# A change to a kernel

A Trainium2 kernel in Tile. Each change is traced through the code before it is run; then its result is given, and at the end why.

## The inputs

From the reference program:

~~~python
D_MODEL = 1024
BATCH = 1
SEQ = 256
DEPTH = 2
GRID_W = 64
CTX_LEN = 256
ATTN_HEADS = 4
ATTN_HEAD_DIM = 64
ATTN_V_DIM = 2 * ATTN_HEAD_DIM
ATTN_WIDTH = ATTN_HEADS * ATTN_V_DIM
QK_WIDTH = ATTN_HEADS * 2 * ATTN_HEAD_DIM
POOL_WINDOWS = (2, 4, 8, 16)
POOL_WIDTH = D_MODEL // 4
POOL_GROUP = POOL_WIDTH // len(POOL_WINDOWS)
CONV_WIDTH = D_MODEL // 4
CONV_KERNEL = 31
CONV_PAD = CONV_KERNEL // 2
MIX_WIDTH = ATTN_WIDTH + POOL_WIDTH + CONV_WIDTH
IN_WIDTH = 2 * QK_WIDTH + ATTN_WIDTH + POOL_WIDTH + 2 * CONV_WIDTH
SPLITS = (QK_WIDTH, 2 * QK_WIDTH, 2 * QK_WIDTH + ATTN_WIDTH,
          2 * QK_WIDTH + ATTN_WIDTH + POOL_WIDTH,
          2 * QK_WIDTH + ATTN_WIDTH + POOL_WIDTH + CONV_WIDTH)
FFN_HIDDEN = ((8 * D_MODEL + 3 * 256 - 1) // (3 * 256)) * 256
ROPE_THETA = 10000.0
EPS = 1e-6
BLOCK_Q = 128
HEAD_DIM = 64
MLA_HEADS = D_MODEL // 2 // HEAD_DIM
MLA_NOPE = 64
MLA_ROPE = 32
MLA_QK = MLA_NOPE + MLA_ROPE
MLA_V = HEAD_DIM
Q_BLOCK = 128
def setup_inputs(seed=0):
    out = dict(first_inputs(seed))
    for name, value in second_inputs(seed + 1).items():
        if name != "x":
            out[name + "_2"] = value
    return out
def setup_inputs(seed=0):
    import zlib
    import numpy as np
    out = dict(_drawn_inputs(seed))
    spreads = {}
    factors = {'norm1_g': 6.968,
     'q_norm_g': 8.0,
     'k_norm_g': 8.0,
     'lambda_q1': 4.4,
     'lambda_k1': 7.047,
     'subln_g': 7.154,
     'pool_scale': 8.0,
     'conv_dw_b': 8.0,
     'conv_ln_g': 8.0,
     'conv_ln_b': 8.0,
     'norm2_g': 5.604,
     'attn_norm_2': 6.51,
     'g_cq_2': 8.0,
     'g_ckv_2': 8.0,
     'g_mla_q_2': 8.0,
     'g_mla_k_2': 8.0,
     'g_dil_q_2': 8.0,
     'g_dil_k_2': 8.0,
     'ffn_norm_2': 2.938,
     'conv_b_2': 6.028,
     'lambda_q2': 8.0}
    for name, (base, spread) in spreads.items():
        noise = np.random.default_rng([zlib.crc32(name.encode()), seed]).standard_normal(out[name].shape)
        drawn = base * np.exp(spread * noise) if base else spread * noise
        out[name] = __import__('jax').numpy.asarray(drawn.astype(out[name].dtype))
    for name, factor in factors.items():
        out[name] = (out[name] * factor).astype(out[name].dtype)
    return out
~~~

## The kernel

This version passes the check below. Parts that the changes do not touch are left out, as marked.

~~~python
import math
from contextlib import ExitStack, nullcontext
import numpy as np
import concourse.bass as bass
import concourse.tile as tile
from concourse import mybir
F32 = mybir.dt.float32
F32R = mybir.dt.float32r
BF16 = mybir.dt.bfloat16
I32 = mybir.dt.int32
AF = mybir.ActivationFunctionType
ALU = mybir.AluOpType
AX = mybir.AxisListType
PSUM = mybir.MemoryType.PSUM if hasattr(mybir, "MemoryType") else bass.MemoryType.PSUM
DRAM = bass.MemoryType.DRAM
P = 128
D = 1024
KD = D // P
SEQ = 256
DEPTH = 2
GRID_W = 64
H1, HD = 4, 64
FF = 2816
NF = FF // P
EPS = 1e-6
CONV_K = 31
CPAD = CONV_K // 2
MH, MQK, MNOPE, MROPE = 8, 96, 64, 32
QL, KVL = 384, 256
DH = 8
THETA = 10000.0
MAGIC = float(0x5F3759DF)
RND = float(1.5 * 2 ** 23)
NEG = -1.0e30
LAG = 2
TAPS = 1.4
C_ID, C_COS, C_SIN, C_INVF, C_SELC, C_SELB, NCONST = 0, 128, 256, 384, 400, 402, 402 + 256
def _bucket(rel):
    nb, n = 16, np.abs(rel)
    max_exact = nb // 2
    large = max_exact + (
        np.log(np.maximum(n, 1).astype(np.float32) / np.float32(max_exact)) / np.float32(math.log(1024 / max_exact))
        * np.float32(nb - max_exact)
    ).astype(np.int32)
    large = np.minimum(large, nb - 1)
    return (rel > 0).astype(np.int32) * nb + np.where(n < max_exact, n, large)
# ... lines 47 to 81 left out
class _Kernel:
    def __init__(self, ctx, tc, io, out):
# ... lines 84 to 87 left out
        pool = lambda name, bufs, **kw: ctx.enter_context(tc.tile_pool(name=name, bufs=bufs, **kw))
# ... lines 89 to 104 left out
    def nm(self, s):
        self.n += 1
        return f"{s}{self.n}"
    def A8(self, shape, dt=F32):
        return self.big.tile(shape, dt, tag="A8", name=self.nm("a8_"))
    def S4(self, shape, dt=F32):
        return self.s4.tile(shape, dt, tag="S4", name=self.nm("s4_"))
    def S2(self, shape, dt=F32):
        return self.s2.tile(shape, dt, tag="S2", name=self.nm("s2_"))
    def sm(self, n, dt=F32):
        assert n <= 32
        t = self.small.tile([P, 32], dt, tag="sm", name=self.nm("sm_"))
        return t[:, :n]
    def bank(self, pool="aux"):
        return getattr(self, pool).tile([P, 512], F32, tag=pool, name=self.nm(f"{pool}_"))
    def dma(self, dst, src):
        last = self.last
        with self.tc.issue_after(last) if last is not None else nullcontext():
            i = self.nc.sync.dma_start(dst, src)
        self.last = getattr(i, "ins", i)
    def mm(self, o, lhsT, rhs, start=True, stop=True):
        self.nc.tensor.matmul(o, lhsT, rhs, start=start, stop=stop)
    def rstd(self, ss, n, inv_d):
        g = self.nc.gpsimd
        v, y = self.sm(n), self.sm(n)
        g.tensor_scalar(v, ss, float(inv_d), EPS, op0=ALU.mult, op1=ALU.add)
        g.tensor_tensor(y, v, self.mhalf[:, :n], op=ALU.pow)
        return y
    def rstd8(self, ss, n, inv_d, extra=1.0):
        v_ = self.nc.vector
        v, y, a = self.sm(n), self.sm(n), self.sm(n)
        v_.tensor_scalar(v, ss, float(inv_d), EPS, op0=ALU.mult, op1=ALU.add)
        v_.tensor_scalar(y.bitcast(I32), v.bitcast(I32), -0.5, MAGIC, op0=ALU.mult, op1=ALU.add)
        for it in range(3):
            v_.scalar_tensor_tensor(a, y, -0.5, y, op0=ALU.mult, op1=ALU.mult)
            v_.tensor_mul(a, a, v)
            v_.scalar_tensor_tensor(y, a, 1.5, y, op0=ALU.add, op1=ALU.mult)
        if extra != 1.0:
            v_.tensor_scalar(y, y, float(extra), None, op0=ALU.mult)
        return y
    def pop(self, n=1):
        for _ in range(min(n, len(self.later))):
            self.later.pop(0)()
    def flush(self):
        self.pop(len(self.later))
    def load(self, view, a, b):
        n = a * b
        raw = self.wraw.tile([P, 1024], F32, tag="raw", name=self.nm("raw_"))
        self.dma(raw[:, :n].rearrange("p (a b) -> p a b", a=a), view)
        return raw
    def piece(self, view, a, b):
        nc = self.nc
        n = a * b
        raw = self.load(view, a, b)
        hl = self.whl.tile([P, 2, 1024], F32R, tag="hl", name=self.nm("hl_"))
        nc.scalar.copy(hl[:, 0, :n], raw[:, :n])
        nc.vector.tensor_sub(hl[:, 1, :n], raw[:, :n], hl[:, 0, :n].bitcast(F32))
        hi = hl[:, 0, :n].rearrange("p (a b) -> p a b", a=a)
        lo = hl[:, 1, :n].rearrange("p (a b) -> p a b", a=a)
        return hi, lo
    def wview(self, w, k0, nk, c0, c1):
        return w[k0 * P:(k0 + nk) * P, c0:c1].rearrange("(k p) c -> p k c", p=P)
    def dense(self, stat, nk, w, c0, c1, toks, evac, splits=None, kpp=None, early=False):
        n = c1 - c0
        splits = splits or [(0, n)]
        kpp = kpp or max(1, 1024 // n)
        banks = {(t, j): self.bank("acc") for t in toks for j in range(len(splits))}
        for k0 in range(0, nk, kpp):
            kn = min(kpp, nk - k0)
            hi, lo = self.piece(self.wview(w, k0, kn, c0, c1), kn, n)
            for t in toks:
                for kk in range(kn):
                    k = k0 + kk
                    for j, (s0, s1) in enumerate(splits):
                        o = banks[t, j][:, :s1 - s0]
                        self.mm(o, stat(0, k, t), hi[:, kk, s0:s1], start=(k == 0), stop=False)
                        self.mm(o, stat(0, k, t), lo[:, kk, s0:s1], start=False, stop=False)
                        self.mm(o, stat(1, k, t), hi[:, kk, s0:s1], start=False, stop=(k == nk - 1))
                if early and k0 == 0:
                    self.flush()
                if k0 + kn == nk:
                    for j, (s0, s1) in enumerate(splits):
                        evac(t, j, banks[t, j][:, :s1 - s0])
            if k0 + kn < nk:
                self.pop(-(-len(self.later) * kpp // (nk - k0 - kn)))
            yield
    def transpose4(self, srcs, rows=P):
        b = self.bank()
        for j, s in enumerate(srcs):
            self.nc.tensor.transpose(b[:rows, j * P:(j + 1) * P], s, self.ident)
        return b[:rows, :len(srcs) * P].rearrange("p (j t) -> p j t", t=P)
    def setup(self):
        nc, io = self.nc, self.io
        km = self.cst.tile([P, NCONST], F32, tag="km", name="km")
# ... lines 199 to 208 left out
        self.mean_w = self.cst.tile([P, P], F32, tag="mean_w", name="mean_w")
        nc.gpsimd.memset(self.mean_w, 1.0 / 256.0)
        self.mean_c = self.mean_w[:, 0:1]
        self.ones = self.cst.tile([P, P], F32, tag="ones", name="ones")
        nc.gpsimd.memset(self.ones, 1.0)
        self.mhalf = self.cst.tile([P, 32], F32, tag="mhalf", name="mhalf")
# ... lines 215 to 222 left out
        self.cs = self.cst.tile([P, KD, 4], F32R, tag="cs", name="cs")
        self.csf = self.cst.tile([P, KD, 2], F32, tag="csf", name="csf")
# ... lines 225 to 228 left out
    def columns(self, items, tag):
        nc = self.nc
        n = max(r + ap.shape[0] for r, ap, _ in items)
        rows = self.setp.tile([n, P], F32, tag=f"rows{tag[:3]}", name=self.nm("rows"))
# ... lines 233 to 236 left out
        def turn():
            b = self.bank()
            nc.tensor.transpose(b[:, :n], rows, self.ident[:n, :n])
            cols = self.lay.tile([P, n], F32, tag=tag, name=self.nm(tag))
            nc.vector.tensor_copy(cols, b[:, :n])
            return cols
        return turn
    def ada_bias(self, l, part, dst):
        self.dma(dst, self.io["b_mod"][l:l + 1, part * D:(part + 1) * D].partition_broadcast(P))
# ... lines 246 to 275 left out
    def ada_sums(self, l, part, streams):
        accs = {s: self.S4([P, D]) for s in streams}
        for k in range(KD):
            raw = self.load(self.wview(self.io["w_mod"][l], k, 1, part * D, (part + 1) * D), 1, D)
            for s in streams:
                c = self.csf[:, k, s:s + 1]
                if k == 0:
                    self.nc.vector.tensor_scalar(accs[s], raw, c, None, op0=ALU.mult)
                else:
                    self.nc.vector.scalar_tensor_tensor(accs[s], raw, c, accs[s], op0=ALU.mult, op1=ALU.add)
            yield
        self._accs = accs
    def rows_to_cols(self, dst, bcol):
        rows, sel = self._rows
        for n in range(2):
            b = self.bank()
            for j in range(4):
                self.mm(b[:, 2 * j:2 * j + 2], rows[n][:, j * P:(j + 1) * P], sel)
            self.nc.vector.tensor_tensor(
                dst[:, 4 * n:4 * n + 4, :], b[:, 0:8].rearrange("p (k s) -> p k s", s=2),
                bcol[:, 4 * n:4 * n + 4].unsqueeze(2).to_broadcast([P, 4, 2]), op=ALU.add)
    def sums_to_cols(self, dst, bcol):
        for s, acc in self._accs.items():
            b = self.bank()
            for j in range(KD):
                self.mm(b[:, j:j + 1], acc[:, j * P:(j + 1) * P], self.ones[:, 0:1])
            self.nc.vector.tensor_add(dst[:, :, s], b[:, 0:KD], bcol)
    def rows_to_gates(self, gates):
        rows, _ = self._rows
        for n in range(2):
            for s, g in enumerate(gates):
                b = self.bank()
                self.mm(b, self.selb[s], rows[n])
                self.nc.vector.tensor_add(g[:, n * 512:(n + 1) * 512], g[:, n * 512:(n + 1) * 512], b)
    def sums_to_gates(self, gates):
        for s, acc in self._accs.items():
            for n in range(2):
                b = self.bank()
                self.mm(b, self.ones, acc[:, n * 512:(n + 1) * 512])
                self.nc.vector.tensor_add(
                    gates[s][:, n * 512:(n + 1) * 512], gates[s][:, n * 512:(n + 1) * 512], b)
    def gate(self, l, part, slot):
        g = self.gatep.tile([P, D], F32, tag=f"gate{slot}", name=self.nm("gate"), bufs=1)
        self.ada_bias(l, part, g)
        return g
    def mean_square(self, x, keep=False):
        ss, v, y = self.sm(2), self.sm(1), self.sm(1)
        if keep:
            y = self.lay.tile([P, 1], F32, tag=self.nm("rs"), name=self.nm("rs"))
        g = self.nc.gpsimd
        for h in range(2):
            junk = self.junkp.tile([P, 512], BF16, tag="junk", name=self.nm("jk"))
            self.nc.scalar.activation(
                junk, x[:, h * 512:(h + 1) * 512], AF.Square, scale=D ** -0.5, accum_out=ss[:, h:h + 1])
        g.tensor_scalar(v, ss[:, 0:1], ss[:, 1:2], EPS, op0=ALU.add, op1=ALU.add)
        g.tensor_tensor(y, v, self.mhalf[:, :1], op=ALU.pow)
        return y
    def parts(self, T):
        if T > 256:
            return [self.A8([P, 4, T], F32R) for _ in range(2)]
        t = self.A8([P, 2, 4, T], F32R)
        return [t[:, 0], t[:, 1]]
    def norm_out(self, T):
        if T <= 256:
            ts = [self.A8([P, 2, 4, T], F32R) for _ in range(2)]
            return [[t[:, 0], t[:, 1]] for t in ts]
        return [[self.A8([P, 4, T], F32R) for _ in range(2)] for _ in range(2)]
    def norm_front(self, x):
        xs, r = self.S4([P, D]), self.mean_square(x)
        for h in range(2):
            cs = slice(h * 512, (h + 1) * 512)
            self.nc.vector.tensor_scalar(xs[:, cs], x[:, cs], r, None, op0=ALU.mult)
        return xs
# ... lines 349 to 371 left out
    def norm_T(self, res, toks, G, S, out, scaled=True):
        for t in toks:
            self.norm_back(self.norm_front(res(t)) if scaled else res(t), t, G, S, out)
    def norm_step(self, res, G, S, out):
        def done(t):
            xs = self.norm_front(res(t))
            self.later.append(lambda: self.norm_back(xs, t, G, S, out))
        return done
    def ffn_pair(self, hT, T, w, fp, act, split=False):
# ... lines 381 to 388 left out
        def products(dst, h, hi, lo, c0, c1):
            for j in range(2):
                o = dst[j][:, c0:c1]
                for kk in range(4):
                    wh, wl = hi[:, kk, j * P:(j + 1) * P], lo[:, kk, j * P:(j + 1) * P]
                    self.mm(o, wh, hT[0][h][:, kk, c0:c1], start=(h == 0 and kk == 0), stop=False)
                    self.mm(o, wh, hT[1][h][:, kk, c0:c1], start=False, stop=False)
                    self.mm(o, wl, hT[0][h][:, kk, c0:c1], start=False, stop=(h == 1 and kk == 3))
        held = []
        for dst, off in ((g, 0), (u, FF)):
            for h in range(2):
                c0 = off + fp * 256
                hi, lo = self.piece(self.wview(w, 4 * h, 4, c0, c0 + 256), 4, 256)
                if split:
                    products(dst, h, hi, lo, 0, 256)
                    held.append((dst, h, hi, lo))
                    self.flush()
                else:
                    products(dst, h, hi, lo, 0, T)
# ... lines 408 to 413 left out
    def glu(self, T):
        nc = self.nc
        def act(f, g, u, hi, lo):
            th = self.S2([P, T])
            nc.scalar.activation(th, g, AF.Tanh, scale=0.5)
            nc.vector.scalar_tensor_tensor(th, th, 1.0, g, op0=ALU.add, op1=ALU.mult)
            nc.vector.scalar_tensor_tensor(th, th, 0.5, u, op0=ALU.mult, op1=ALU.mult)
            nc.scalar.copy(hi, th)
            nc.vector.tensor_sub(lo, th, hi.bitcast(F32))
        return act
# ... lines 424 to 441 left out
    def ffn_narrow(self, hT, w1, w2, act, evac, done=None):
        acc = [[self.bank("acc") for _ in range(2)] for _ in range(2)]
        def second(fps, hids):
# ... lines 445 to 448 left out
            for t in range(2):
                for n in range(2):
# ... lines 451 to 457 left out
                    if fps[-1] == NF // 2 - 1:
                        evac(t, n, acc[t][n])
                        self.flush()
                if done is not None and fps[-1] == NF // 2 - 1:
                    done(t)
        hids, last = {}, NF // 2 - 1
        for fp in range(NF // 2):
            yield from self.ffn_pair(hT, 256, w1, fp, act)
            hids[fp] = self._hid
            if 0 < fp < last:
# ... lines 468 to 472 left out
    def ffn_wide(self, hT, w1, w2, act, evac, done):
        def second(acc, fps, hids, n, first, last):
            ps = [self.piece(self.wview(w2, 2 * fp, 2, n * 512, (n + 1) * 512), 2, 512) for fp in fps]
            for t in range(4):
# ... lines 477 to 484 left out
                if last:
                    evac(t, n, acc[t])
                    self.flush()
                    if n == 1 and fps[-1] == NF // 2 - 1:
                        done(t)
        for fps in (range(0, 6), range(6, 11)):
            hids, prev = {}, None
            acc = [self.bank("acc") for _ in range(4)]
            for fp in fps:
                yield from self.ffn_pair(hT, 512, w1, fp, act, split=(fp == 0))
                hids[fp] = self._hid
                if prev is not None:
# ... lines 497 to 508 left out
    def setup1(self, l):
# ... lines 510 to 528 left out
        lay = lambda shape, tag: self.lay.tile(
            shape, F32, tag=tag if len(shape) == 4 and shape[1] == 2 or tag == "poolw" else f"{tag}{l}", name=f"{tag}{l}")
        gb = self.setp.tile([P, 6, HD], F32, tag="gb", name=self.nm("gb"))
# ... lines 532 to 538 left out
        S = _Space()
# ... lines 540 to 565 left out
    def modulation(self, S, l, which, gname):
        lay = lambda tag: self.lay.tile([P, 2, KD], F32, tag=f"{tag}{l}{which}", name=f"{tag}{l}{which}")
        G, Sv = lay("G"), lay("S")
        for s in range(2):
            self.nc.vector.scalar_tensor_tensor(
                G[:, s, :], S.mod[:, 2 * which + 1, :, s], 1.0, S.cols[:, S.at[gname]:S.at[gname] + KD],
                op0=ALU.add, op1=ALU.mult)
            self.nc.vector.tensor_copy(Sv[:, s, :], S.mod[:, 2 * which, :, s])
        return (lambda t: G[:, t // 2, :]), (lambda t: Sv[:, t // 2, :])
    def start(self):
# ... lines 576 to 584 left out
        G = self.lay.tile([P, 2, KD], F32, tag="G00", name="G00")
        Sv = self.lay.tile([P, 2, KD], F32, tag="S00", name="S00")
# ... lines 587 to 614 left out
        def turn():
            for t in range(4):
                x = res[t // 2][:, t % 2, :]
                nc.vector.tensor_scalar(x, x, self.mean_square(x), None, op0=ALU.mult)
                for h in range(2):
                    b = self.transpose4([x[:, (4 * h + j) * P:(4 * h + j + 1) * P] for j in range(4)])
                    dst = xT[h][:, :, t * P:(t + 1) * P]
                    if h == 0:
                        nc.vector.tensor_copy(dst, b)
                    else:
                        nc.scalar.copy(dst, b)
# ... lines 626 to 645 left out
        S = self.setup1(0)
# ... lines 647 to 656 left out
    def qk_chunk(self, S, which, stat, w_in, toks, dstT, rq, gname):
# ... lines 658 to 661 left out
        def evac(t, j, b):
            nc.scalar.copy(s[:, t, :], b)
            sq = self.S2([P, 512])
            nc.scalar.activation(sq, b, AF.Square)
            nc.vector.tensor_reduce(ssq[:, t * 8:(t + 1) * 8], sq.rearrange("p (g d) -> p g d", d=HD), AX.X, ALU.add)
        def rope(t):
            sv = s[:, t, :].rearrange("p (g d) -> p g d", d=HD)
            tmp = self.S2([P, 8, HD])
            s4 = sv.rearrange("p g (i e) -> p g i e", e=2)
            t4 = tmp.rearrange("p g (i e) -> p g i e", e=2)
            B4 = S.ropeB[:, which, t, :].rearrange("p (i e) -> p i e", e=2)
            for e in range(2):
                nc.vector.tensor_mul(
                    t4[:, :, :, e], s4[:, :, :, 1 - e], B4[:, :, e].unsqueeze(1).to_broadcast([P, 8, 32]))
            nc.vector.tensor_mul(sv, sv, S.ropeA[:, which, t, :].unsqueeze(1).to_broadcast([P, 8, HD]))
            nc.vector.tensor_add(sv, sv, tmp)
        def finish(t):
            if t < 2:
                rope(t)
            if which == 1:
                sv = s[:, t, :].rearrange("p (g d) -> p g d", d=HD)
                nc.vector.tensor_mul(
                    sv, sv, self.rk[:, t * 8:(t + 1) * 8].unsqueeze(2).to_broadcast([P, 8, HD]))
        def turn(t):
            b2 = self.transpose4([s[:, t, j * P:(j + 1) * P] for j in range(4)])
            d = dstT[:, :, t * P:(t + 1) * P]
            if t < 2:
                nc.scalar.copy(d, b2)
            else:
                nc.scalar.activation(d, b2, AF.Identity, scale=S.col(gname))
        c0 = which * 512
        yield from self.dense(stat, KD, w_in, c0, c0 + 512, toks, evac)
        r = self.rstd8(ssq[:, :8 * nt], 8 * nt, 1.0 / HD, HD ** -0.5 if which == 0 else 1.0)
        if which == 0:
# ... lines 696 to 701 left out
    def out_proj(self, mstat, w, T, evac, done, first=4):
        k1, k2 = first, 4 - first
        nt = T // P
        toks = range(nt)
        def mms(o, t, k, hi, lo, start, stop):
            self.mm(o, mstat(0, k, t), hi, start=start, stop=False)
            self.mm(o, mstat(0, k, t), lo, start=False, stop=False)
            self.mm(o, mstat(1, k, t), hi, start=False, stop=stop)
        if nt == 2:
            acc = [[self.bank("acc") for _ in range(2)] for _ in toks]
            cs = [slice(0, 512), slice(512, 1024)]
            for k in range(k1, k1 + 4):
                hi, lo = self.piece(self.wview(w, k, 1, 0, D), 1, D)
                for t in toks:
                    for n in range(2):
                        mms(acc[t][n], t, k, hi[:, 0, cs[n]], lo[:, 0, cs[n]], k == k1, False)
                yield
            ps = [self.piece(self.wview(w, k, 1, 0, D), 1, D) for k in range(k2, k2 + 4)]
            for t in toks:
                for n in range(2):
                    for k in range(4):
                        mms(acc[t][n], t, k2 + k, ps[k][0][:, 0, cs[n]], ps[k][1][:, 0, cs[n]], False, k == 3)
                    evac(t, n, acc[t][n])
                self.flush()
                done(t)
            return
        for n in range(2):
            acc = [self.bank("acc") for _ in toks]
            load = lambda k: self.piece(self.wview(w, k, 2, n * 512, (n + 1) * 512), 2, 512)
            if n == 0:
                for k0 in (k1, k1 + 2):
                    hi, lo = load(k0)
                    for t in toks:
                        for j in range(2):
                            mms(acc[t], t, k0 + j, hi[:, j, :], lo[:, j, :], k0 + j == k1, False)
                    yield
            ks = (k2, k2 + 2) if n == 0 else (k1, k1 + 2, k2, k2 + 2)
            ps = [load(k0) for k0 in ks]
            for t in toks:
                for i, k0 in enumerate(ks):
                    for j in range(2):
                        mms(acc[t], t, k0 + j, ps[i][0][:, j, :], ps[i][1][:, j, :],
                            n == 1 and i == 0 and j == 0, i == len(ks) - 1 and j == 1)
                evac(t, n, acc[t])
                self.flush()
                if n == 1:
                    done(t)
    def layer1(self, l, S, xin, hT):
# ... lines 750 to 753 left out
        TQ = len(q_toks) * P
# ... lines 755 to 758 left out
        if l > 0:
            conv = self.conv_proj(hT, w_in, TQ, len(streams))
            next(conv)
            self.flush()
            for _ in conv:
                pass
# ... lines 765 to 769 left out
        rq = self.lay.tile([P, 4, 8], F32, tag=f"rq{l}", name=f"rq{l}")
        def main():
            yield from self.qk_chunk(S, 0, stat, w_in, q_toks, qT, rq, "q_norm_g")
            yield from self.qk_chunk(S, 1, stat, w_in, kv_toks, kT, rq, "k_norm_g")
            yield from self.pool_mix(S, stat, w_in, q_toks, band, mB)
            v.append(self.A8([P, 4, 512]))
            yield from self.dense(
                stat, KD, w_in, 1024, 1536, kv_toks, lambda t, j, b: nc.scalar.copy(v[0][:, t, :], b))
        v = []
        self.weave(main(), self.conv_mix(S, TQ, len(streams), mB), TAPS)
        self.flush()
        v = v[0]
        mA = self.parts(TQ)
        mstat = lambda hl, k, t: (mA if k < 4 else mB)[hl][:, k % 4, t * P:(t + 1) * P]
        res = {}
        def add(gts):
            def evac(t, n, b):
                cs = slice(n * 512, (n + 1) * 512)
                tmp = self.S2([P, 512])
                nc.vector.tensor_mul(tmp, b, gts[t // 2][:, cs])
                r = res[t // 2][:, t % 2, cs]
                nc.vector.tensor_add(r, r, tmp)
            return evac
        hT2 = None
        if not last:
            gates = [self.gate(l, 2, s) for s in streams]
            def side():
                yield from self.ada_rows_parts(l, 2)
                self.rows_to_gates(gates)
                for p, d in ((3, 2), (4, 3)):
                    yield from self.ada_rows_parts(l, p)
                    self.rows_to_cols(S.mod[:, d], S.part(p))
            rf = lambda t: res[t // 2][:, t % 2, :]
            out = self.out_proj(mstat, io["w_out"][l], TQ, add(gates), lambda t: done(t))
            def side_all():
                yield from side()
                for _ in range(2):
                    next(out)
                    yield
# ... lines 809 to 817 left out
            def side2():
# ... lines 819 to 822 left out
                nxt.append(self.setup1(l + 1))
                yield from self.ada_sums(l, 5, streams)
                self.sums_to_gates(g2)
                nx = nxt[0]
                nx.rest()
                yield from self.setup2()
                self.gate_next = self.gate(l + 1, 2, 2)
                for p, d, st in ((0, 0, [0, 1]), (1, 1, [0, 1]), (3, 2, [0]), (4, 3, [0])):
                    yield from self.ada_sums(l + 1, p, st)
                    self.sums_to_cols(nx.mod[:, d], nx.part(p))
                yield from self.ada_sums(l + 1, 2, [0])
                self.sums_to_gates([self.gate_next])
            end = {}
            def done_ffn(t):
                if t == 0:
                    end["hT"] = self.norm_out(512)
                    end["step"] = self.norm_step(rf, *self.modulation(nxt[0], l + 1, 0, "n1"), end["hT"])
                end["step"](t)
# ... lines 841 to 852 left out
        for _ in out:
            pass
        self.flush()
        g2 = [self.gate(l, 5, 0)]
        def side3():
            yield from self.ada_sums(l, 5, [0])
            self.sums_to_gates(g2)
            bias.extend(self.dil_bias())
            nxt.append(self.prepare2(0))
            yield
            yield
            nxt[0].rest()
# ... lines 865 to 869 left out
    def reload(self, name):
        r = self.A8([P, 2, D])
        for tt in range(2):
            self.dma(r[:, tt, :], self.io[name][0, tt * P:(tt + 1) * P, :])
        return r
    def weave(self, main, side, rate):
        due = 0.0
        for _ in main:
            due += rate
            while due >= 1.0:
                due -= 1.0
                next(side, None)
        for _ in side:
            pass
    def pool_mix(self, S, stat, w_in, q_toks, band, mB):
# ... lines 885 to 888 left out
            def average(gp):
                pb = self.bank()
                for g in range(2):
                    for kt in range(2):
                        self.mm(pb[:, g * 256:(g + 1) * 256], u[:, kt, gp * P:(gp + 1) * P],
                                band[:, kt, 2 * gp + g, :], start=(kt == 0), stop=(kt == 1))
                nc.scalar.copy(pT[0:64, gp, :], pb[0:64, 0:256])
                nc.scalar.copy(pT[64:128, gp, :], pb[64:128, 256:512])
            def mix(gp):
                yb = self.bank()
                self.mm(yb[:, 0:256], S.pw[:, gp, :], pT[:, gp, :])
                hi, lo = (mB[q][:, gp, s * 256:(s + 1) * 256] for q in range(2))
                nc.scalar.activation(hi, yb[:, 0:256], AF.Identity, scale=S.col("ps", gp))
                nc.vector.scalar_tensor_tensor(
                    lo, yb[:, 0:256], S.col("ps", gp), hi.bitcast(F32), op0=ALU.mult, op1=ALU.subtract)
# ... lines 904 to 908 left out
        for k0 in range(0, KD, 4):
# ... lines 910 to 921 left out
            if k0 == 0:
                self.flush()
            yield
    def conv_room(self, ns):
        nc = self.nc
        self.up = up = self.conv.tile([P, 2, ns, SEQ + 2 * CPAD], F32, tag="up", name=self.nm("up"))
        nc.gpsimd.memset(up[:, :, :, 0:CPAD], 0.0)
        nc.gpsimd.memset(up[:, :, :, CPAD + SEQ:], 0.0)
    def conv_gate(self, ct, a, b, T, ns):
        th = self.S2([P, T])
        self.nc.scalar.activation(th, b[:, :T], AF.Tanh, scale=0.5)
        self.nc.vector.scalar_tensor_tensor(
            self.up[:, ct, :, CPAD:CPAD + SEQ], th.rearrange("p (s t) -> p s t", s=ns), 1.0,
            a[:, :T].rearrange("p (s t) -> p s t", s=ns), op0=ALU.add, op1=ALU.mult)
# ... lines 936 to 997 left out
    def diff_attention(self, S, qT, kT, v, rq, toks, mA, lag):
# ... lines 999 to 1022 left out
        def back(h, t, p):
            kt = keys(t)
            if h == 0:
                obank[t] = self.bank("ob")
            tb = self.transpose4([p[:, 0, j * P:(j + 1) * P] for j in range(len(kt))])
            aT = self.S2([P, len(kt), P])
            nc.scalar.copy(aT, tb)
            for j in range(len(kt)):
                self.mm(obank[t][:, h * P:(h + 1) * P], aT[:, j, :], v[:, kt[j], h * P:(h + 1) * P],
                        start=(j == 0), stop=(j == len(kt) - 1))
            if h == H1 - 1:
                norm(t)
# ... lines 1035 to 1044 left out
            def turn():
                tb = self.transpose4([on[:, i, :] for i in range(H1)])
                hi, lo = (mA[q][:, :, t * P:(t + 1) * P] for q in range(2))
                nc.scalar.activation(hi, tb, AF.Identity, scale=S.sg)
                nc.vector.scalar_tensor_tensor(lo, tb, S.sg, hi.bitcast(F32), op0=ALU.mult, op1=ALU.subtract)
            self.later.append(turn)
        run = []
        for t in toks:
            for h in range(H1):
                run.append((h, t, front(h, t)))
                if h == 3:
                    self.flush()
                if len(run) > lag:
                    back(*run.pop(0))
# ... lines 1059 to 1062 left out
    def setup2(self):
        nc, io = self.nc, self.io
        pr = self.small.tile([2, P], I32, tag="posr", name="posr", bufs=1)
        self.dma(pr, io["positions_2"].rearrange("o (t p) -> (o t) p", p=P))
        rb = self.small.tile([33, 8], F32, tag="relb", name="relb", bufs=1)
# ... lines 1068 to 1073 left out
        prf = self.small.tile([2, P], F32, tag="posf", name="posf", bufs=1)
# ... lines 1075 to 1097 left out
        self.mcos = self.lay.tile([P, 2, 16], F32, tag="mcos", name="mcos")
        self.msin = self.lay.tile([P, 2, 16], F32, tag="msin", name="msin")
# ... lines 1100 to 1107 left out
        yield
        yield
        dr = self.dram.tile([8, P, 511], F32, tag="dbias", name="dbias")
        nc.scalar.dma_start(dr, bv.unsqueeze(1).to_broadcast([8, P, 511]))
        self.dr = dr
    def dil_bias(self):
        out = []
        a = self.dr[:, :, :]
        for qt in range(2):
            t = self.A8([P, DH, SEQ])
            src = bass.AP(tensor=a.tensor, offset=a.offset + 255 - qt * P, ap=[[510, P], [P * 511, DH], [1, SEQ]])
            self.dma(t, src)
            out.append(t)
        return out
    def prepare2(self, l):
        nc, io = self.nc, self.io
        rows = lambda ap: ap.rearrange("(k p) -> k p", p=P)
        at, it, r = {}, [], 0
        for name, ap in (
            ("an", rows(io["attn_norm_2"][l])), ("fn", rows(io["ffn_norm_2"][l])), ("cq", rows(io["g_cq_2"][l])),
            ("ckv", rows(io["g_ckv_2"][l])), ("cb", rows(io["conv_b_2"][l])), ("w0", rows(io["conv_w_2"][l, 0])),
            ("mq", io["g_mla_q_2"][l:l + 1, 0:MNOPE]), ("mk", io["g_mla_k_2"][l:l + 1, 0:MNOPE]),
        ):
            at[name] = r
            it.append((r, ap, 0))
            r += ap.shape[0]
        for name in ("g_dil_q_2", "g_dil_k_2"):
            at[name] = r
            it += [(r, io[name][l:l + 1, :], 0), (r, io[name][l:l + 1, :], HD)]
            r += 1
        ta = self.columns(it, f"c2a_{l}")
        tb = self.columns([(0, rows(io["conv_w_2"][l, 1]), 0), (44, rows(io["conv_w_2"][l, 2]), 0)], f"c2b_{l}")
        gb = self.setp.tile([P, 2, MROPE], F32, tag="gb2", name=self.nm("gb"))
        for j, name in enumerate(("g_mla_q_2", "g_mla_k_2")):
            self.dma(gb[:, j, :], io[name][l:l + 1, MNOPE:MQK].partition_broadcast(P))
        S = _Space()
        def rest():
            ca, cb = ta(), tb()
            lay = lambda shape, tag: self.lay.tile(shape, F32, tag=f"{tag}{l}", name=f"{tag}{l}")
            S.cols = lambda name, n: ca[:, at[name]:at[name] + n]
            S.col = lambda name, j=0: ca[:, at[name] + j:at[name] + j + 1]
            S.wc = lambda t, f: (
                ca[:, at["w0"] + f:at["w0"] + f + 1] if t == 0 else cb[:, (t - 1) * 44 + f:(t - 1) * 44 + f + 1])
            S.kgain = lay([P, 1], "kgain")
            nc.vector.memset(S.kgain, 1.0)
            nc.vector.tensor_mul(S.kgain[0:MNOPE], S.col("mq")[0:MNOPE], S.col("mk")[0:MNOPE])
            S.dgain = lay([P, 1], "dgain")
            nc.vector.tensor_mul(S.dgain, S.col("g_dil_q_2"), S.col("g_dil_k_2"))
            S.rA, S.rB = lay([P, 2, 2, MROPE], "mropeA"), lay([P, 2, 2, MROPE], "mropeB")
            for j in range(2):
                for tt in range(2):
                    for e in range(2):
                        sl, so = slice(e * 16, (e + 1) * 16), slice((1 - e) * 16, (2 - e) * 16)
                        nc.vector.tensor_mul(S.rA[:, j, tt, sl], self.mcos[:, tt, :], gb[:, j, sl])
                        nc.vector.scalar_tensor_tensor(
                            S.rB[:, j, tt, sl], self.msin[:, tt, :], -1.0 if e == 0 else 1.0, gb[:, j, so],
                            op0=ALU.mult, op1=ALU.mult)
        S.rest = rest
        return S
    def norm2(self, xres, space, end):
        def done(t):
            if t == 0:
                end["hT"], end["rs"] = self.norm_out(SEQ), {}
            gain = space().cols("an", KD)
            x = xres[:, t, :]
            end["rs"][t] = self.mean_square(x, keep=True)
            self.later.append(lambda: self.norm_back(x, t, lambda t: gain, None, end["hT"]))
        return done
    def layer2(self, l, S, xres, bias, begin):
        nc, io = self.nc, self.io
        toks = [0, 1]
        last = l == DEPTH - 1
        hT, rs = begin["hT"], begin["rs"]
        rA, rB, col, wc, kgain, dgain = S.rA, S.rB, S.col, S.wc, S.kgain, S.dgain
        lay = lambda shape, tag: self.lay.tile(shape, F32, tag=f"{tag}{l}", name=f"{tag}{l}")
        def rope(x, which, t, heads):
            tmp = self.S2([P, heads, MROPE])
            for e in range(2):
                sl, so = slice(e * 16, (e + 1) * 16), slice((1 - e) * 16, (2 - e) * 16)
                nc.vector.tensor_mul(
                    tmp[:, :, sl], x[:, :, so], rB[:, which, t, sl].unsqueeze(1).to_broadcast([P, heads, 16]))
            nc.vector.tensor_mul(x, x, rA[:, which, t, :].unsqueeze(1).to_broadcast([P, heads, MROPE]))
            nc.vector.tensor_add(x, x, tmp)
        res = lambda t: xres[:, t, :]
        stat = lambda hl, k, t: hT[hl][k // 4][:, k % 4, t * P:(t + 1) * P]
        w_in = io["w_in_2"][l]
        mm, rstd = self.mm, self.rstd8
        lat = self.A8([P, 2, QL + KVL + MROPE])
        lat = {t: lat[:, t, :] for t in toks}
        ms, skr = {t: self.sm(2) for t in toks}, {t: self.sm(1) for t in toks}
        def square(b, t, n, out):
            jk = self.junkp.tile([P, 512], BF16, tag="junk", name=self.nm("jk"))
            nc.scalar.activation(jk[:, :n], b, AF.Square, scale=rs[t], accum_out=out)
        latT = [self.A8([P, 5, SEQ], F32R) for _ in range(2)]
        def turn_latent(t, q, j0, j1, g):
            for j in range(j0, j1):
                v = lat[t][:, j * P:(j + 1) * P]
                nc.vector.tensor_scalar(v, v, rl[t][q], None, op0=ALU.mult)
            b = self.transpose4([lat[t][:, j * P:(j + 1) * P] for j in range(j0, j1)])
            for j in range(j0, j1):
                hi, lo = (latT[x][:, j, t * P:(t + 1) * P] for x in range(2))
                gc = col(g, j - j0)
                nc.scalar.activation(hi, b[:, j - j0, :], AF.Identity, scale=gc)
                nc.vector.scalar_tensor_tensor(
                    lo, b[:, j - j0, :], gc, hi.bitcast(F32), op0=ALU.mult, op1=ALU.subtract)
        rl = {t: {} for t in toks}
        def ev_cq(t, j, b):
            nc.scalar.activation(lat[t][:, 0:QL], b, AF.Identity, scale=rs[t])
            square(b, t, QL, ms[t][:, 0:1])
            rl[t][0] = self.rstd(ms[t][:, 0:1], 1, 1.0 / QL)
            self.later.append(lambda: turn_latent(t, 0, 0, 3, "cq"))
        def ev_ckv(t, j, b):
            nc.scalar.activation(lat[t][:, QL:], b, AF.Identity, scale=rs[t])
            square(b[:, 0:KVL], t, KVL, ms[t][:, 1:2])
            square(b[:, KVL:], t, MROPE, skr[t])
            rl[t][1] = self.rstd(ms[t][:, 1:2], 1, 1.0 / KVL)
            self.later.append(lambda: turn_latent(t, 1, 3, 5, "ckv"))
            rope(lat[t][:, QL + KVL:].unsqueeze(1), 1, t, 1)
        dT = self.A8([P, 2, 4, SEQ])
        dqT, dkT = dT[:, 0], dT[:, 1]
        drq = lay([P, 2, 8], "drq")
        def dil_chunk(which, c0, dstT):
            sv = self.S4([P, 2, 512])
            def evac(t, j, b):
                s, sq, ssq = sv[:, t, :], self.S2([P, 512]), self.sm(8)
                nc.scalar.activation(s, b, AF.Identity, scale=rs[t])
                nc.scalar.activation(sq, b, AF.Square, scale=rs[t])
                nc.vector.tensor_reduce(ssq, sq.rearrange("p (g d) -> p g d", d=HD), AX.X, ALU.add)
                r8 = rstd(ssq, 8, 1.0 / HD, HD ** -0.5 if which == 0 else 1.0)
                if which == 0:
                    nc.vector.tensor_copy(drq[:, t, :], r8)
                else:
                    s3 = s.rearrange("p (g d) -> p g d", d=HD)
                    nc.vector.tensor_mul(s3, s3, r8.unsqueeze(2).to_broadcast([P, 8, HD]))
                def turn():
                    b2 = self.transpose4([s[:, j * P:(j + 1) * P] for j in range(4)])
                    d = dstT[:, :, t * P:(t + 1) * P]
                    if which == 0:
                        nc.scalar.copy(d, b2)
                    else:
                        nc.scalar.activation(d, b2, AF.Identity, scale=dgain)
                self.later.append(turn)
            yield from self.dense(stat, KD, w_in, c0, c0 + 512, toks, evac)
        base = QL + KVL + MROPE
        lstat = lambda hl, k, t: latT[hl][:, k, t * P:(t + 1) * P]
        qT, kT = self.A8([P, MH, SEQ]), self.A8([P, MH, SEQ])
        vv = self.A8([P, 2, 2, 512])
        mrq = lay([P, 2, 8], "mrq")
        qs, ssq, ks, ssk = {}, {}, {}, {}
        def ev_q(t, j, b):
            if j == 0:
                qs[t], ssq[t] = self.S4([P, MH, MQK]), self.sm(8)
            q3 = b.rearrange("p (h d) -> p h d", d=MQK)
            hs = slice(4 * j, 4 * j + 4)
            nc.scalar.copy(qs[t][:, hs, :], q3)
            sq = self.S2([P, 4, MQK])
            nc.scalar.activation(sq, q3, AF.Square)
            nc.vector.tensor_reduce(ssq[t][:, hs], sq, AX.X, ALU.add)
            if j == 0:
                return
            rope(qs[t][:, :, MNOPE:], 0, t, MH)
            nc.vector.tensor_copy(mrq[:, t, :], rstd(ssq[t], 8, 1.0 / MQK, MQK ** -0.5))
            def turn(g):
                b2 = self.transpose4([qs[t][:, 4 * g + i, :] for i in range(4)], rows=MQK)
                nc.scalar.copy(qT[0:MQK, 4 * g:4 * g + 4, t * P:(t + 1) * P], b2)
            for g in range(2):
                self.later.append(lambda g=g: turn(g))
        def ev_kv(t, j, b):
            if j == 0:
                if t == 0:
                    kk = self.A8([P, 2, MH, MQK])
                    ks[0], ks[1] = kk[:, 0], kk[:, 1]
                ssk[t] = self.sm(8)
            b3 = b.rearrange("p (h d) -> p h d", d=P)
            hs = slice(4 * j, 4 * j + 4)
            nc.scalar.copy(ks[t][:, hs, 0:MNOPE], b3[:, :, 0:MNOPE])
            nc.scalar.copy(vv[:, 0, t, 256 * j:256 * (j + 1)].rearrange("p (h d) -> p h d", d=64), b3[:, :, MNOPE:])
            sq = self.S2([P, 4, MNOPE])
            nc.scalar.activation(sq, b3[:, :, 0:MNOPE], AF.Square)
            nc.vector.tensor_reduce(ssk[t][:, hs], sq, AX.X, ALU.add)
            if j == 0:
                return
            nc.vector.tensor_scalar(ssk[t], ssk[t], skr[t], None, op0=ALU.add)
            r8 = rstd(ssk[t], 8, 1.0 / MQK)
            nc.vector.tensor_mul(
                ks[t][:, :, 0:MNOPE], ks[t][:, :, 0:MNOPE], r8.unsqueeze(2).to_broadcast([P, MH, MNOPE]))
            nc.vector.tensor_mul(
                ks[t][:, :, MNOPE:], lat[t][:, QL + KVL:].unsqueeze(1).to_broadcast([P, MH, MROPE]),
                r8.unsqueeze(2).to_broadcast([P, MH, MROPE]))
            def turn(g):
                b2 = self.transpose4([ks[t][:, 4 * g + i, :] for i in range(4)], rows=MQK)
                nc.scalar.activation(
                    kT[0:MQK, 4 * g:4 * g + 4, t * P:(t + 1) * P], b2, AF.Identity, scale=kgain[0:MQK])
            for g in range(2):
                self.later.append(lambda g=g: turn(g))
        def drain(g):
            for _ in g:
                pass
        drain(self.dense(stat, KD, w_in, 0, QL, toks, ev_cq, kpp=2, early=True))
        drain(self.dense(stat, KD, w_in, QL, base, toks, ev_ckv, kpp=2))
        drain(dil_chunk(0, base, dqT))
        drain(self.dense(lstat, 3, io["w_uq_2"][l], 0, 768, toks, ev_q, splits=[(0, 384), (384, 768)]))
        drain(self.dense(lambda hl, k, t: lstat(hl, 3 + k, t), 2, io["w_ukv_2"][l], 0, D, toks, ev_kv,
                         splits=[(0, 512), (512, 1024)]))
        drain(dil_chunk(1, base + 512, dkT))
        mix = [self.A8([P, 8, SEQ], F32R) for _ in range(2)]
        turned = []
        def attention(q_of, k_of, rqt, bias_of, vi):
            st = {}
            def front(t, hp):
                if hp == 0:
                    st[t] = [None, self.sm(8)]
                d = st[t][1]
                sb = self.bank().rearrange("p (h k) -> p h k", h=2)
                for i in range(2):
                    mm(sb[:, i, :], q_of(hp + 2 * i, t), k_of(hp + 2 * i))
                p, mx, nm = self.S2([P, 2, SEQ]), self.sm(2), self.sm(2)
                rr = rqt[:, t, hp:hp + 3:2]
                if bias_of is None:
                    nc.vector.tensor_reduce(mx, sb, AX.X, ALU.max)
                    nc.vector.scalar_tensor_tensor(nm, mx, -1.0, rr, op0=ALU.mult, op1=ALU.mult)
                else:
                    for i in range(2):
                        nc.vector.scalar_tensor_tensor(
                            p[:, i, :], sb[:, i, :], rr[:, i:i + 1], bias_of(hp + 2 * i, t),
                            op0=ALU.mult, op1=ALU.add)
                    nc.vector.tensor_reduce(mx, p, AX.X, ALU.max)
                    nc.vector.tensor_scalar(nm, mx, -1.0, None, op0=ALU.mult)
                for i in range(2):
                    h = hp + 2 * i
                    if bias_of is None:
                        nc.scalar.activation(p[:, i, :], sb[:, i, :], AF.Exp, scale=rr[:, i:i + 1],
                                             bias=nm[:, i:i + 1], accum_out=d[:, h:h + 1])
                    else:
                        nc.scalar.activation(
                            p[:, i, :], p[:, i, :], AF.Exp, bias=nm[:, i:i + 1], accum_out=d[:, h:h + 1])
                return t, hp, p
            def back(t, hp, p):
                if hp == 0:
                    st[t][0] = self.bank("ob")
                ob, d = st[t]
                tb = self.transpose4([p[:, i, j * P:(j + 1) * P] for i in range(2) for j in range(2)])
                pT = self.S2([P, 4, P])
                nc.scalar.copy(pT, tb)
                for i in range(2):
                    h = hp + 2 * i
                    for j in range(2):
                        mm(ob[:, h * 64:(h + 1) * 64], pT[:, 2 * i + j, :], vv[:, vi, j, h * 64:(h + 1) * 64],
                           start=(j == 0), stop=(j == 1))
                if hp < 5:
                    return
                rc = self.sm(8)
                nc.vector.reciprocal(rc, d)
                on = self.S2([P, 512])
                nc.vector.tensor_mul(
                    on.rearrange("p (h d) -> p h d", d=64), ob.rearrange("p (h d) -> p h d", d=64),
                    rc.unsqueeze(2).to_broadcast([P, 8, 64]))
                def turn():
                    tb = self.transpose4([on[:, j * P:(j + 1) * P] for j in range(4)])
                    hi, lo = (mix[q][:, 4 * vi:4 * vi + 4, t * P:(t + 1) * P] for q in range(2))
                    nc.scalar.copy(hi, tb)
                    nc.vector.tensor_sub(lo, tb, hi.bitcast(F32))
                    turned.append(t)
                self.later.append(turn)
            run = []
            for t in toks:
                for hp in (0, 1, 4, 5):
                    run.append(front(t, hp))
                    self.pop()
                    if len(run) > LAG:
                        back(*run.pop(0))
                    yield
            for x in run:
                back(*x)
                yield
        sl = lambda h: slice((h % 2) * 64, (h % 2) * 64 + 64)
        def main():
            yield from attention(
                lambda h, t: qT[0:MQK, h, t * P:(t + 1) * P], lambda h: kT[0:MQK, h, :], mrq, None, 0)
            yield from attention(
                lambda h, t: dqT[sl(h), h // 2, t * P:(t + 1) * P], lambda h: dkT[sl(h), h // 2, :], drq,
                lambda h, t: bias[t][:, h, :], 1)
        def ev_add(t, n, b):
            cs = slice(n * 512, (n + 1) * 512)
            nc.vector.tensor_add(res(t)[:, cs], res(t)[:, cs], b)
        out = self.out_proj(lambda hl, k, t: mix[hl][:, k, t * P:(t + 1) * P],
                            io["w_out_2"][l], SEQ, ev_add, lambda t: done(t), first=0)
        def side():
            yield from self.dense(
                stat, KD, w_in, base + 1024, base + 1536, toks,
                lambda t, j, b: nc.scalar.activation(vv[:, 1, t, :], b, AF.Identity, scale=rs[t]))
            while len(turned) < 2:
                yield
            for _ in range(4):
                next(out)
                yield
                yield
        self.weave(main(), side(), 0.8)
        hT2 = self.norm_out(SEQ)
        done = self.norm_step(res, lambda t: S.cols("fn", KD), None, hT2)
        drain(out)
        self.flush()
        nxt, end = [], {}
        def side2():
            if not last:
                yield
                yield
                nxt.append(self.prepare2(l + 1))
                yield
                yield
                nxt[0].rest()
        self.weave(
            self.ffn_narrow(hT2, io["w_up_2"][l], io["w_down_2"][l], self.conv_glu(wc, lambda f: col("cb", f)), ev_add,
                            self.store if last else self.norm2(xres, lambda: nxt[0], end)), side2(), 0.5)
        return None if last else nxt[0], end
    def run(self):
        self.setup()
        S, hT = self.start()
        S, x, hT = self.layer1(0, S, None, hT)
        self.store = lambda t: self.nc.sync.dma_start(self.out[0, t * P:(t + 1) * P, :], x[:, t, :])
        S, bias, begin = self.layer1(1, S, x, hT)
        for l in range(DEPTH):
            S, begin = self.layer2(l, S, x, bias, begin)
_INS = [
    "x", "c", "ctx", "c_ctx", "w_mod", "b_mod", "norm1_g", "w_in", "q_norm_g", "k_norm_g", "lambda_q1", "lambda_k1",
    "lambda_q2", "lambda_k2", "subln_g", "pool_w", "pool_scale", "conv_dw_w", "conv_dw_b", "conv_ln_g", "conv_ln_b",
    "w_out", "norm2_g", "w_ffn_in", "w_ffn_out", "positions_2", "rel_bias_2", "attn_norm_2", "w_in_2", "g_cq_2",
    "g_ckv_2", "w_uq_2", "w_ukv_2", "g_mla_q_2", "g_mla_k_2", "g_dil_q_2", "g_dil_k_2", "w_out_2", "ffn_norm_2",
    "w_up_2", "conv_w_2", "conv_b_2", "w_down_2",
]
def kernel(**inputs):
    import concourse.bacc as bacc
    from concourse.bass_utils import run_bass_kernel_spmd
    nc = bacc.Bacc("TRN2", target_bir_lowering=False, num_devices=1)
    arrays, io = {}, {}
    for name in _INS:
        arrays[f"in_{name}_dram"] = np.ascontiguousarray(inputs[name])
    for name, a in _constants().items():
        arrays[f"in_{name}_dram"] = a
    for full, a in arrays.items():
        io[full[3:-5]] = nc.dram_tensor(full, a.shape, mybir.dt.from_np(a.dtype), kind="ExternalInput").ap()
    out = nc.dram_tensor("out_0_dram", (1, SEQ, D), F32, kind="ExternalOutput").ap()
    with tile.TileContext(nc) as tc:
        with ExitStack() as ctx:
            _Kernel(ctx, tc, io, out).run()
    r = run_bass_kernel_spmd(nc, [arrays], core_ids=[0])
    return r.results[0]["out_0_dram"]
~~~

## The check

Each version is built for the chip and then run in the instruction-level simulator with its race detector on. The run must end, and the outputs must be finite and agree with the reference within bounds. A version can fail by a data race, a semaphore race, a deadlock, NaN or inf, wrong values, a read of memory that it has not written, or a refusal by the build. The simulator fills memory that was never written with NaN and refuses most reads of bytes that still belong to an earlier tile. Tile gives a tile its slot at its first write; tiles of one tag take their slots in the order in which the code first writes them, while other ready work may be reordered; a deadlock over slots is found when the kernel is built. The race detector takes semaphore waits and drains, with what follows from them, as order. Queue order serves between TensorE's matmuls and transposes, except in the row-tile case below; on another engine it does not order a compute instruction's write after an earlier compute instruction's read, whatever the distance. It also counts as data races, when nothing orders them, two engines on one PSUM bank and 32-partition quadrant, reads included; two matmuls from different row tiles of one tiling mode into one bank and quadrant; and two Pool instructions in which different Q7 cores both read or both write the same 16 partitions, the cores being counted from each operand's start partition. A wait on an engine's compute instruction covers its earlier compute instructions. Most reads of SBUF or PSUM bytes last written under another tensor's name are refused, padding included.

## Change 1, to the kernel above

~~~diff
--- before.py
+++ after.py
@@ -1309,7 +1309,6 @@
         drain(self.dense(lstat, 3, io["w_uq_2"][l], 0, 768, toks, ev_q, splits=[(0, 384), (384, 768)]))
         drain(self.dense(lambda hl, k, t: lstat(hl, 3 + k, t), 2, io["w_ukv_2"][l], 0, D, toks, ev_kv,
                          splits=[(0, 512), (512, 1024)]))
-        drain(dil_chunk(1, base + 512, dkT))
         mix = [self.A8([P, 8, SEQ], F32R) for _ in range(2)]
         turned = []
         def attention(q_of, k_of, rqt, bias_of, vi):
@@ -1393,6 +1392,8 @@
         out = self.out_proj(lambda hl, k, t: mix[hl][:, k, t * P:(t + 1) * P],
                             io["w_out_2"][l], SEQ, ev_add, lambda t: done(t), first=0)
         def side():
+            yield from dil_chunk(1, base + 512, dkT)
+            self.flush()
             yield from self.dense(
                 stat, KD, w_in, base + 1024, base + 1536, toks,
                 lambda t, j, b: nc.scalar.activation(vv[:, 1, t, :], b, AF.Identity, scale=rs[t]))
~~~

### Trace

1. The diff, by hunk.
 - Hunk 1 removes `drain(dil_chunk(1, base + 512, dkT))` from between the `w_ukv_2` dense and `mix`. That call used tag S4 (`sv`), two "acc" banks, raw/hl pieces, `dkT` (half of `dT`, tag A8), and the list `self.later`.
 - Hunk 2 adds `yield from dil_chunk(1, base + 512, dkT)` and `self.flush()` at the head of `side()`, which `self.weave(main(), side(), 0.8)` drives. The same buffers are touched, now between attention steps.

2. Does `dkT` still get written before the second attention reads it? In `dil_chunk`, `n` = 512, so `kpp` = 2 and `nk` = 8, which gives four pieces and four yields. `weave` gives, after main yields 1 to 10, a running total of 0, 1, 2, 3, 4, 4, 5, 6, 7, 8 side calls. Call 4 evacuates both tokens and appends two `turn`s. Call 5, after main yield 7, runs `self.flush()`. The first attention has 8 + 2 = 10 yields, so the first read of `dkT` comes in trip 11. The write is earlier in the code, and Tile makes the dependency.

3. Does `vv[:, 1]` arrive in time? Its dense takes calls 5 to 8, with `evac` inside call 8, after main yield 10. The first `back` with `vi` = 1 is in trip 13. That is in time too.

4. Could `out_proj` start before `mix` is ready? Call 9 reaches `while len(turned) < 2`, after main yield 12. The first attention's last turn is appended in trip 10, so it has run once the list has drained. If it were still pending, the loop would yield. The guard itself holds this order.

5. PSUM: the added dense takes two "acc" banks, the V dense two more, and `out_proj` four, one group after another, all written by TensorE. The transposes use "aux". The buffer counts sit in the left-out part of `__init__`. Each group is evacuated in code before the next group's first write, so no circular wait shows. `sv` has tag S4, whose count is also left out. The `qs` tiles are read last by the q turns, which the `w_ukv_2` dense pops (next step), so no later-coded release is visible for them.

6. What else did the removed drain do? Its `dense` contains `self.pop(-(-len(self.later) * kpp // (nk - k0 - kn)))`, so it ran whatever was pending. The list must be followed up to the attention.
 - The `w_uq_2` dense ends with `ev_q` at j = 1 for both tokens, leaving four q turns.
 - The `w_ukv_2` dense has `n` = 1024, so `kpp` = 1, and `nk` = 2. At k0 = 0, `pop` takes ceil(4 · 1 / 1) = 4, so `qT` is fully written.
 - At k0 = 1, `k0 + kn < nk` is 2 < 2, false, so nothing is popped. In this trip `ev_kv` at j = 1 appends `turn(0)` and `turn(1)` for t = 0 and for t = 1. Four K turns remain.
 - Those turns hold the only writes of `kT`: `nc.scalar.activation(kT[0:MQK, 4 * g:4 * g + 4, t * P:(t + 1) * P], b2, ...)`.
 In the old code the removed dense popped ceil(4 · 2 / 6) = 2, then ceil(2 · 2 / 4) = 1, then ceil(1 · 2 / 2) = 1, which ran all four before `main()`.

7. Does anything now run them before the first read of `kT`? After the `w_ukv_2` drain come the allocation of `mix` and definitions. `out_proj(...)` and `side()` only create generators. `weave` starts with `for _ in main`, so `front(0, 0)` comes first. It codes `mm(sb[:, i, :], q_of(hp + 2 * i, t), k_of(hp + 2 * i))`, with `k_of` = `kT[0:MQK, h, :]`, for h = 0 and 2 over all 256 columns. The first `self.pop()` follows `front`, and side's first call comes only after main yield 2. No write of this `kT` precedes the read in code, so Tile has no producer to wait for.

8. Later trips are wrong as well. `front(0, 1)` comes after one pop, which wrote only t = 0, g = 0; columns 128 to 255 of heads 1 and 3 are unwritten. `front(0, 4)` comes after two pops and lacks t = 1 for heads 4 and 6. The new `self.flush()` is reached only after main yield 7 and cannot help.

9. Weighing: the new side order feeds `dkT`, `vv` and `mix` in time. The removed drain also carried the pops that write `kT`. The first attention matmul of layer 0 reads a `kT` tile with no earlier write, on every schedule. The forecast is a refused read of unwritten memory; NaN in the scores would be only its consequence.

Verdict before the run: it reads memory that it has not written, or goes out of bounds (chance of passing: 3 in 100).

### Result

The version read memory that it had not written, or went out of bounds.

~~~text
RuntimeError: Attempt to read data for sbuf tensor a8_1370_8662 (id: 1089) accessed memory that's potentially conflicting with
  - a8_1366_8657 (line 109, 
~~~

## Trying a fix

Steps 6 and 7 found this fault. The refused `a8_1370_8662` (id 1089) is likely `kT`; on that reading, counting `A8` names back makes `a8_1366_8657`, the owner of line 109, `latT[0]`. The message is cut there. A flush before the attention supplies the missing writes.

~~~diff
--- before.py
+++ after.py
@@ -1310,4 +1310,5 @@
         drain(self.dense(lambda hl, k, t: lstat(hl, 3 + k, t), 2, io["w_ukv_2"][l], 0, D, toks, ev_kv,
                          splits=[(0, 512), (512, 1024)]))
+        self.flush()
         mix = [self.A8([P, 8, SEQ], F32R) for _ in range(2)]
         turned = []
~~~

The flush codes all four K turns after the `w_ukv_2` evacuations and before `front(0, 0)`, so `kT` is whole and Tile orders its reads. The moved chunk still feeds `dkT` before trip 11. New risk lies in the left-out counts: its `sm` and S2 tiles now fall while attention tiles are live. Those live sets stay small, and a second hidden fault seems unlikely. Chance of passing: 88 in 100.

The patched version passed the check.

The pass confirms that the four K turns were the missing writes and that no second fault lay behind them in this check; the patched version was not run on a chip. The patch cures the fault and keeps the moved chunk in `side()`. It gives up coding the K turns between weight pieces: they now stand back to back. By the code, a flush at the head of `main()` would serve as well; that was not run.

## Why change 1 failed

The check refuses most reads of bytes that still belong to an earlier tile, a matmul's operands included, and Tile can order a read only after a write that the code has already issued. Before the change, `drain(dil_chunk(1, base + 512, dkT))` protected the read: the pops inside its `dense` took 2, 1 and 1 of the pending turns. The kernel would be wrong on a chip too: by the code, the matmul multiplies leftover bytes as keys. Not run there.

The trace in hindsight. Steps 6 and 7 decided it. One false count: step 8, "`front(0, 4)` comes after two pops". Three turns have run by then: two by `self.pop()`, and one in side's first call after main yield 2, where the added dense pops ceil(2 · 2 / 6) = 1. That third turn writes heads 0 to 3 for t = 1, so heads 4 and 6 still lack t = 1 and the step's conclusion stands. The patched version keeps side's order, so its pass settles step 5's doubt about the acc and S4 counts, left out in `__init__`, for that version.

To carry over. When a block whose calls run deferred turns is moved or removed, list the turns that it ran, and check that each one is still called before the first coded read of the bytes that it writes.
